# A change to a kernel

A Trainium2 kernel in Tile. Each change is traced through the code before it is run; then its result is given, and at the end why.

## The inputs

From the reference program:

~~~python
D_MODEL = 1024
BATCH = 1
SEQ = 256
DEPTH = 2
MEM_LEN = 256
D_RG = 1024
RG_BLOCKS = 4
RG_BLOCK = D_RG // RG_BLOCKS
RG_C = 8.0
CONV_W = 4
D_ML = 1024
ML_HEADS = 4
ML_HEAD_DIM = D_ML // ML_HEADS
ML_CHUNK = 128
D_XA = 1024
XA_HEADS = 4
XA_HEAD_DIM = D_XA // XA_HEADS
N_BRANCH = 3
N_IN = 2 * D_RG + 2 * D_ML + 2 * ML_HEADS + D_XA + N_BRANCH * D_MODEL
D_FF = 3584
N_EXPERTS = 8
TOP_K = 2
MOE_BLOCK = 128
N_DENSE = (DEPTH + 1) // 2
N_MOE = DEPTH // 2
EPS = 1e-6
DEPTH_2 = 1
GRID_W = 64
DILATED_GROUPS = ((128, 1), (512, 4), (2048, 16))
N_GROUPS_A = len(DILATED_GROUPS)
HEADS_PER_GROUP_A = 8
HEAD_DIM_A = 64
N_HEADS_A = N_GROUPS_A * HEADS_PER_GROUP_A
GROUP_WIDTH_A = HEADS_PER_GROUP_A * HEAD_DIM_A
A_QKV_WIDTH = 3 * N_HEADS_A * HEAD_DIM_A
BAND_BLK = 64
N_HEADS_B = 8
N_KV_B = 2
GQA_GROUP_B = N_HEADS_B // N_KV_B
HEAD_DIM_B = 128
B_Q_WIDTH = N_HEADS_B * HEAD_DIM_B
B_KV_WIDTH = N_KV_B * HEAD_DIM_B
ROPE_THETA = 10000.0
Q_BLOCK = 128
N_BRANCHES = 2
def setup_inputs(seed=0):
    out = dict(first_inputs(seed))
    for name, value in second_inputs(seed + 1).items():
        if name != "x":
            out[name + "_2"] = value
    return out
def setup_inputs(seed=0):
    import zlib
    import numpy as np
    out = dict(_drawn_inputs(seed))
    spreads = {}
    factors = {'rg_b_a': 8.0,
     'rg_b_x': 4.617,
     'ml_b_i': 64.0,
     'mem_norm_g': 7.066,
     'mix_norm_2': 6.999,
     'b_gate_2': 8.0,
     'q_norm_2': 8.0,
     'k_norm_2': 8.0,
     'ffn2_norm_2': 2.901}
    for name, (base, spread) in spreads.items():
        noise = np.random.default_rng([zlib.crc32(name.encode()), seed]).standard_normal(out[name].shape)
        drawn = base * np.exp(spread * noise) if base else spread * noise
        out[name] = jnp.asarray(drawn.astype(out[name].dtype))
    for name, factor in factors.items():
        out[name] = (out[name] * factor).astype(out[name].dtype)
    return out
~~~

## The kernel

This version passes the check below. Parts that the changes do not touch are left out, as marked.

~~~python
import math
from contextlib import ExitStack
import numpy as np
import concourse.bass as bass
import concourse.tile as tile
from concourse import mybir
F32 = mybir.dt.float32
F32R = mybir.dt.float32r
I32 = mybir.dt.int32
U32 = mybir.dt.uint32
AF = mybir.ActivationFunctionType
OP = mybir.AluOpType
AX = mybir.AxisListType
E = mybir.EngineType
P = 128
T = 256
D = 1024
DK = D // P
# ... lines 19 to 26 left out
RAW_BUFS = 4
CHUNK = 2048
SPLIT_BUFS = 3
# ... lines 30 to 63 left out
def _prm_index():
    at, n = {}, 0
    for name, w in PRM_L:
        for l in range(2):
            at[name, l] = n
            n += w
    for name, w in PRM_2:
        at[name] = n
        n += w
    return at, n
CST = [("ident", 128), ("tri", 128), ("cmask", 512), ("iota", 128), ("iota8", 8),
       ("cos", 256), ("sin", 256), ("sel", 512)]
def _cst_index():
    at, n = {}, 0
    for name, w in CST:
        at[name] = (n, w)
        n += w
    return at, n
def _constants():
    at, n = _cst_index()
    c = np.zeros((P, n), np.float32)
    def put(name, a):
        o, w = at[name]
# ... lines 87 to 108 left out
def layout(x):
    f = {k: np.asarray(v) for k, v in x.items()}
    a = {}
    def fm(t):
        return np.ascontiguousarray(t.T.reshape(DK, P, T).transpose(1, 0, 2))
# ... lines 114 to 116 left out
    at, n = _prm_index()
    prm = np.zeros((P, n), np.float32)
    for name, w in PRM_L:
        for l in range(2):
            v = f[name][l]
            if v.ndim == 2:
                v = v.reshape(4, DK, P).transpose(2, 1, 0).reshape(P, 32)
            else:
                v = _feat(v)
            prm[:, at[name, l]:at[name, l] + w] = v
    rp = np.concatenate([np.arange(0, P, 2), np.arange(1, P, 2)])
    for name, w in PRM_2:
# ... lines 129 to 131 left out
        prm[:, at[name]:at[name] + w] = _feat(v)
# ... lines 133 to 136 left out
    a["rw"] = np.ascontiguousarray(f["router_w"][0].reshape(DK, P, 8).transpose(1, 0, 2))
# ... lines 138 to 155 left out
        a["m" + nm] = np.ascontiguousarray(
            w.reshape(8, 2, 4, P, FFB, 512).transpose(0, 4, 1, 3, 2, 5)).reshape(8 * FFB * 2, P, 2048)
    w = f["moe_w2"][0]
    a["mw2"] = np.ascontiguousarray(
        w.reshape(8, FFB, 4, P, 2, 512).transpose(0, 1, 4, 3, 2, 5)).reshape(8 * FFB * 2, P, 2048)
    for i in (1, 2):
        a[f"f{i}w1"], a[f"f{i}w3"] = _ws(f[f"ffn{i}_w1_2"][0]), _ws(f[f"ffn{i}_w3_2"][0])
        a[f"f{i}w2"] = _ws_down(f[f"ffn{i}_w2_2"][0])
    w = f["w_in_2"][0]
    pa = w[:, :4608].reshape(D, 3, 3, 4, 2, 64)
    qk = pa[:, :2].transpose(0, 3, 2, 1, 4, 5).reshape(D, 3072)
    pv = pa[:, 2].reshape(D, 3, 2, 256).transpose(0, 2, 1, 3).reshape(D, 1536)
    gq = w[:, 4608:5632].reshape(D, 8, P)[:, :, rp].reshape(D, 1024)
    gk = w[:, 5632:5888].reshape(D, 2, P)[:, :, rp].reshape(D, 256)
    a["win2"] = _ws(np.concatenate([qk, pv, gq, gk, w[:, 5888:]], 1))
    a["wa2"] = _ws(f["w_branch_a_2"][0])
    a["wb2"] = _ws(f["w_branch_b_2"][0])
    a["wo2"] = _ws(f["w_out_2"][0])
    perm = _perm()
    tab = np.concatenate([f["rel_bias_2"], np.full((1, 24), NEG, np.float32)], 0)
    ti = perm.reshape(2, P)
    bias = np.zeros((8, P, 2, 512), np.float32)
    for g, dil in enumerate((1, 4, 16)):
        for qt in range(2):
            q = ti[qt][:, None]
            k = (perm if g == 0 else ti[qt])[None, :]
            rel = k - q
            ok = (rel % dil == 0) & (np.abs(rel) <= 64 * dil)
            idx = np.where(ok, _buckets(np.where(ok, rel // dil, 0) * dil), 32)
            o, n = ((0, 256), (256, 128), (384, 128))[g]
            bias[:, :, qt, o:o + n] = tab[idx][:, :, g * 8:g * 8 + 8].transpose(2, 0, 1)
    a["bias2"] = bias.reshape(8, P, 1024)
# ... lines 188 to 203 stand in the diff
        self.cst = ctx.enter_context(tc.tile_pool(name="cst", bufs=1))
        self.stream = ctx.enter_context(tc.tile_pool(name="stream", bufs=1))
        self.act = ctx.enter_context(tc.tile_pool(name="act", bufs=1))
        self.ps = ctx.enter_context(tc.tile_pool(name="ps", bufs=1, space=bass.MemoryType.PSUM))
        self.uid = 0
        self.open = {}
    def name(self, s):
        self.uid += 1
        return f"{s}_{self.uid}"
    def psum(self):
        return self.ps.tile([P, 512], F32, name=self.name("ps"), tag="ps", bufs=8)
# ... lines 215 to 229 stand in the diff
        return self.act.tile([P, n], dt, name=self.name("s"), tag=f"s{n}", bufs=16 if n <= 4 else 8 if n <= 16 else 3)
    def run(self, steps, small=False, before=lambda i, j: None):
# ... lines 232 to 250 stand in the diff
            e = flat[ns].shape[-1]
            hi, lo = (self.stream.tile([P, CHUNK], F32R, name=self.name(n), tag=n, bufs=SPLIT_BUFS)[:, :e]
                      for n in ("wh", "wl"))
            for s in parts(ns):
                if small:
                    t = self.t2k()
                    nc.sync.dma_start(t, flat[ns][:, s])
                else:
                    t = raw[ns][:, s]
                nc.scalar.copy(hi[:, s], t)
                self.tt(lo[:, s], t, hi.bitcast(F32)[:, s], OP.subtract)
            split.append((hi, lo))
            if not small:
                raw[ns] = None
        holds, n = [], 0
        for s in steps:
            if s.hold:
                holds.append(n)
            n += len(s.chunks)
        used = 0
        for s in steps:
            if s.hold:
                holds.pop(0)
            need = used + len(s.chunks)
            look = min(len(flat), need + s.look - 1, *holds[:1]) if s.chunks else 0
            load()
            while ns < look:
                do_split()
                ns += 1
                load()
            got = split[used:need]
            for i in range(used, need):
                split[i] = None
            used = need
            s.fn(*got)
    def mm3(self, out, lh, ll, rh, rl, first, last):
        mm = self.nc.tensor.matmul
        mm(out, lh, rh, start=first, stop=False)
        mm(out, lh, rl, start=False, stop=False)
        mm(out, ll, rh, start=False, stop=last)
    def tt(self, out, a, b, op=OP.mult):
        self.nc.vector.tensor_tensor(out=out, in0=a, in1=b, op=op)
    def stt(self, out, a, s, b, op0, op1):
        self.nc.vector.scalar_tensor_tensor(out, a, s, b, op0=op0, op1=op1)
    def ts(self, out, a, s1, s2=None, op0=OP.mult, op1=None):
        if op1 is None:
            self.nc.vector.tensor_scalar(out, a, s1, None, op0=op0)
        else:
            self.nc.vector.tensor_scalar(out, a, s1, s2, op0=op0, op1=op1)
# ... lines 300 to 305 stand in the diff
        else:
            self.actf(hi, src, AF.Identity, scale=scale)
            self.stt(lo, src, scale, hi.bitcast(F32), OP.mult, OP.subtract)
    def split_pair(self, src, hi, lo, scales):
        halves = [slice(m * T, (m + 1) * T) for m in range(2)]
# ... lines 311 to 317 stand in the diff
        return x
    def rsqrt(self, src, n, scale):
        w = self.small(6 * n)
        v, vh, y, a = (w[:, i * n:(i + 1) * n] for i in range(4))
        ti = self.small(n, I32)
        self.ts(v, src, scale, EPS, OP.mult, OP.add)
        self.ts(ti, v.bitcast(I32), 1, None, OP.logical_shift_right)
        self.ts(vh, v, -0.5)
        self.ts(ti, ti, -1.0, float(0x5F3759DF), OP.mult, OP.add)
        cur = ti.bitcast(F32)
        for _ in range(3):
            self.tt(a, cur, cur)
            self.tt(a, a, vh)
            self.stt(y, a, 1.5, cur, OP.add, OP.mult)
            cur = y
        return y
    def rows(self, col):
        p = self.psum()
        for t in range(2):
            self.nc.tensor.transpose(p[:, t * P:(t + 1) * P], col[:, t:t + 1].to_broadcast([P, P]), self.ident)
        return p[:, :T]
    def sumsq(self, m, src, acc):
        if m == 0:
            self.actf(acc, src, AF.Square)
        else:
            s = self.t1k()
            self.actf(s, src, AF.Square)
            self.tt(acc, acc, s, OP.add)
    def cols(self, acc, p, o=0):
        for t in range(2):
            self.nc.tensor.matmul(p[:, o + t:o + t + 1], acc[:, t * P:(t + 1) * P], self.ones[:, 0:1],
                                  start=True, stop=True)
    def rstd_cols(self, acc):
        p = self.psum()
        self.cols(acc, p)
        return self.rsqrt(p[:, :2], 2, 1.0 / D)
    def rstd_rows(self, acc):
        p = self.rows(self.rstd_cols(acc))
        r = self.t1k()
        self.nc.scalar.copy(r, p)
        return r
    def zmm(self, w, x, nk=DK):
        hi, lo = w
        p = self.psum()
        for k in range(nk):
            for m in range(2):
                o = k * 256 + m * P
                self.mm3(p[:, m * T:(m + 1) * T], hi[:, o:o + P], lo[:, o:o + P],
                         self.fx(x, k, 0), self.fx(x, k, 1), k == 0 and m == 0, k == nk - 1 and m == 1)
        return p
    def wide(self, w, x, p, m=0, nk=DK, cols=256, koff=0, first=True, last=True):
        hi, lo = w
        for k in range(nk):
# ... lines 371 to 377 stand in the diff
            if not z:
                self.nc.tensor.matmul(p[:, :T], lo[:, o:o + P], xh, start=False, stop=False)
        return p
    def zfold(self, w, x, out, nk=DK):
        for m in range(2):
            p = self.wide(w, x, self.psum(), m, nk)
            o = out[:, m * T:(m + 1) * T]
            self.nc.scalar.copy(o, p[:, T:])
            self.tt(o, p[:, :T], o, OP.add)
        return out
    @staticmethod
    def fx(x, k, i):
        return x[k // 2][i][:, (k % 2) * T:(k % 2 + 1) * T]
    @staticmethod
    def f2(tiles, k):
        return tiles[k // 2][:, (k % 2) * T:(k % 2 + 1) * T]
    def zmm_tok(self, w, x):
        hi, lo = w
        p = self.psum()
        for t in range(2):
            for k in range(DK):
                xh = self.fx(x, k, 0)[:, t * P:(t + 1) * P]
                xl = self.fx(x, k, 1)[:, t * P:(t + 1) * P]
                self.mm3(p[:, t * T:(t + 1) * T], xh, xl, hi[:, k * T:(k + 1) * T], lo[:, k * T:(k + 1) * T],
                         k == 0, k == DK - 1)
        return p
    def prm(self, name, l=None, i=0, n=1, half=False):
        at = self.prm_at[name if l is None else (name, l)]
        return (self.prmh_t if half else self.prm_t)[:, at + i:at + i + n]
    def c(self, name):
        o, w = self.cst_at[name]
        return self.cst_t[:, o:o + w]
    def setup(self):
# ... lines 411 to 415 left out
        self.memt = [self.half("mem") for _ in range(4)]
        self.X = self.cst.tile([P, DK, T], F32, name="X")
# ... lines 418 to 431 left out
    def late_setup(self):
# ... lines 433 to 439 left out
        self.rw = self.cst.tile([P, DK, 8], F32, name="rw")
# ... lines 441 to 448 left out
        nc.scalar.copy(z[:, 0:P], self.ident)
        nc.scalar.copy(z[:, T + P:], self.ident)
        nc.scalar.copy(self.pad, z.rearrange("p (a t) -> p a t", a=2))
        self.softplus()
    def log1p_exp_neg(self, e, out, tmp):
# ... lines 454 to 458 left out
        self.ts(out, s2, 1.0 / 17, 1.0 / 15, OP.mult, OP.add)
# ... lines 460 to 462 left out
        self.stt(out, out, 2.0, s, OP.mult, OP.mult)
    def softplus(self):
# ... lines 465 to 470 left out
        self.ts(a, lam, -1.0, 0.0, OP.mult, OP.max)
# ... lines 472 to 476 left out
    def norm_scaled(self, g, rs):
        hs = []
        for j in range(4):
            t = self.t2k()
            self.tt(t.rearrange("p (k t) -> p k t", k=2), self.X_pair(j), rs[:, None, :].to_broadcast([P, 2, T]))
            hs.append(self.pair())
# ... lines 483 to 491 left out
    def normalized(self, es, sums):
        r = self.small(len(es))
        self.nc.vector.reciprocal(r, sums)
        for i, e in enumerate(es):
            self.ts(e, e, r[:, i:i + 1])
    def mixer(self, l):
        nc, A = self.nc, self.A
        S = {}
        steps = []
        def step(chunks, fn):
            return Step(chunks, fn)
        wz = lambda i, c: A[f"wz{l}"][4 * i + c]
        def mem_prep():
            g = self.prm("mem_norm_g", l, 0, 8)
            S["mem"] = [self.pair() for _ in range(4)]
            for j in range(4):
                self.split_pair(self.memt[j], *S["mem"][j], [g[:, 2 * j + m:2 * j + m + 1] for m in range(2)])
        def mem_sq():
            self.macc = self.t1k()
            for m in range(DK):
# ... lines 512 to 515 left out
        def mem_rows():
            self.mrow = self.cst.tile([P, T], F32, name="mrow")
            nc.scalar.copy(self.mrow, self.rows(self.mcol))
        def x_sq():
            for m in range(DK):
# ... lines 521 to 523 left out
        def x_rows():
            self.xrow = self.t1k()
            nc.scalar.copy(self.xrow, self.rows(self.xcol))
        def x_norm():
            S["h"] = self.norm_scaled(self.prm("norm_mix_g", l, 0, 8), self.xrow)
        def kvk(c):
            def fn(w):
                S["mk", c] = self.zmm(w, S["mem"])
            return Step([A[f"wkv{l}"][c]], fn, fine=l == 0 and c == 0)
# ... lines 533 to 539 left out
        def kvv(c):
            def fn(w):
                p = self.zmm_tok(w, S["mem"])
                S["mv", c] = self.pair()
# ... lines 544 to 549 left out
        def gate(b, c):
            def fn(w):
                g = self.zfold(w, S["h"], self.half("g"))
                for m in range(2):
                    s = slice(m * T, (m + 1) * T)
# ... lines 555 to 563 left out
        def xs(h):
            def fn():
# ... lines 566 to 573 left out
                mx, sm = self.small(2), self.small(2)
# ... lines 575 to 577 left out
                for t in range(2):
                    s = slice(t * T, (t + 1) * T)
# ... lines 580 to 594 left out
                        o = t * T + d * P
                        self.mm3(p[:, d * T:(d + 1) * T], vh[:, o:o + P], vl[:, o:o + P],
                                 ph[:, t * T:(t + 1) * T], pl[:, t * T:(t + 1) * T], t == 0, t == 1)
                S["yxa", h] = self.split2k(p)
            return step([], fn)
        def branch(b, c, key, how):
            def fn(w):
                p = self.zmm(w, [S[key, i] for i in range(4)])
                g = S.pop(("g", b, c))
                if how == "first":
                    S["mg", c] = self.half("mg")
                    self.stt(S["mg", c], g, 1.0, p, OP.add, OP.mult)
                else:
                    t = self.t2k()
                    self.stt(t, g, 1.0, p, OP.add, OP.mult)
                    self.tt(S["mg", c], S["mg", c], t, OP.add)
                    if how == "last":
                        S["mgs", c] = self.split2k(S["mg", c], 0.5)
            return step([A[f"wbr{l}"][4 * b + c]], fn)
        def conv(p, c, wn, bn):
            y = self.t2k()
            xs = [p[:, m * T:(m + 1) * T] for m in range(2)]
            os = [y[:, m * T:(m + 1) * T] for m in range(2)]
            for m in range(2):
                self.actf(os[m], xs[m], AF.Identity, scale=self.prm(wn, l, 4 * (2 * c + m) + 3),
                          bias=self.prm(bn, l, 2 * c + m))
            for d in range(1, 4):
                for m in range(2):
                    self.stt(os[m][:, d:], xs[m][:, :T - d], self.prm(wn, l, 4 * (2 * c + m) + 3 - d), os[m][:, d:],
                             OP.mult, OP.add)
            return y
        def uchunk(c):
# ... lines 627 to 635 stand in the diff
                S["c", c] = self.split2k(y)
            return step([wz(2, c)], fn)
        def axchunk(c):
            def fn(w):
                p = self.zmm(w, S["h"])
                y = conv(p, c, "conv_rg_w", "conv_rg_b")
                S["xc", c] = y
                S["xcs", c] = self.split2k(y)
            return step([wz(0, c)], fn)
        def ifgate():
            def fn(w):
                hi, lo = w
                p = self.psum()
                for k in range(DK):
                    o = slice(k * 8, k * 8 + 8)
                    self.mm3(p[:8, :T], hi[:, o], lo[:, o], self.fx(S["h"], k, 0), self.fx(S["h"], k, 1),
                             k == 0, k == DK - 1)
                S["if"] = self.t1k()
                nc.scalar.copy(S["if"][:8, :], p[:8, :T])
            return step([A[f"wif{l}"][0]], fn)
        def ifcols():
            def fn():
                x = S.pop("if")
                p = self.psum()
                for t in range(2):
                    nc.tensor.transpose(p[:, t * 8:t * 8 + 8], x[:8, t * P:(t + 1) * P], self.ident[:8, :8])
                z = self.small(16)
                for t in range(2):
                    self.tt(z[:, t * 8:t * 8 + 8], p[:, t * 8:t * 8 + 8], self.bif[:, l * 8:l * 8 + 8], OP.add)
                zv = z.rearrange("p (t g) -> p t g", t=2)
                ig, fg = zv[:, :, 0:4], zv[:, :, 4:8]
                w = self.small(40)
# ... lines 668 to 672 left out
                self.stt(lf, fg, 0.0, lf, OP.min, OP.subtract)
                S["ig"], S["lf"] = ig, w[:, 24:32]
            return step([], fn)
        def ifcum():
            def fn():
# ... lines 678 to 683 left out
                B, q = self.small(8), self.small(8)
                self.tt(B, p[:, :8], lf, OP.add)
                self.tt(q.rearrange("p (t g) -> p t g", t=2), S.pop("ig"), B.rearrange("p (t g) -> p t g", t=2),
                        OP.subtract)
                S["B"], S["ps"] = B, q
            return step([], fn)
        def ifrows():
            def fn():
                p = self.psum()
                for i, x in enumerate((S["ps"], S.pop("B"))):
# ... lines 694 to 698 left out
                nc.vector.tensor_tensor_scan(R, self.ones4, p[:4, :T], 0.0, op0=OP.mult, op1=OP.max)
# ... lines 700 to 705 left out
        def ifem():
            def fn():
# ... lines 708 to 711 left out
                S["em"] = self.small(8)
                nc.vector.tensor_copy(S["em"], p[:, :8])
            return step([], fn)
        def mq(h):
            def fn(w):
                hi, lo = w
                ch, cl = S.pop(("c", h))
                uh, ul = S.pop(("u", h))
                for i, key in enumerate(("q", "k")):
                    p = self.psum()
                    for m in range(2):
                        for k in range(2):
                            o = (i * 2 + k) * 256 + m * P
                            s = slice(k * T, (k + 1) * T)
                            self.mm3(p[:, m * T:(m + 1) * T], hi[:, o:o + P], lo[:, o:o + P], ch[:, s], cl[:, s],
# ... lines 727 to 729 left out
                for t in range(2):
                    for k in range(2):
                        o = (4 + k) * 256
                        s = slice(k * T + t * P, k * T + (t + 1) * P)
                        self.mm3(p[:, t * T:(t + 1) * T], uh[:, s], ul[:, s], hi[:, o:o + 256], lo[:, o:o + 256],
# ... lines 735 to 737 left out
        def ms(h):
            def fn():
# ... lines 740 to 745 left out
                for t in range(2):
                    for d in range(2):
                        o = d * T + t * P
                        s = slice(d * T, (d + 1) * T)
# ... lines 750 to 753 left out
                for t in range(2):
                    s = slice(t * T, (t + 1) * T)
                    self.stt(arg[:, s], p2[:, :T], S["ps"][:, t * 4 + h:t * 4 + h + 1], cm[:, s], OP.add, OP.min)
# ... lines 757 to 760 left out
        def mn(h):
            def fn():
# ... lines 763 to 769 left out
                for d in range(2):
                    for t in range(2):
                        o = t * T + d * P
                        s = slice(t * T, (t + 1) * T)
                        self.mm3(p[:, d * T:(d + 1) * T], vh[:, o:o + P], vl[:, o:o + P], wh[:, s], wl[:, s],
                                 t == 0, t == 1)
                S["den", h] = self.small(2)
                self.stt(S["den", h], pd[:, :2], -1.0, S["em"].rearrange("p (t g) -> p t g", t=2)[:, :, h],
                         OP.mult, OP.max)
# ... lines 779 to 781 left out
                self.stt(y, S.pop(("o", h)), 1.0, p, OP.add, OP.mult)
# ... lines 783 to 788 left out
        def mc(h):
            def fn():
                p = self.psum()
                self.cols(S.pop(("sq", h)), p)
                r, v = S.pop(("den", h)), self.small(2)
                self.tt(v, p[:, :2], r)
                self.tt(v, v, r)
                S["rml", h] = self.small(2)
                self.tt(S["rml", h], self.rsqrt(v, 2, 0.25 / 256), r)
            return step([], fn)
        def mnorm(h):
            def fn():
                if True:
# ... lines 802 to 805 left out
                    S["yml", h] = self.pair()
                    self.split_pair(y, *S["yml", h], [self.prm("ml_norm_g", l, 2 * h + m, half=True) for m in range(2)])
            return step([], fn)
        def rgw(cc):
            def fn(w):
                hi, lo = w
                for bl in range(2):
# ... lines 813 to 815 left out
                    for g, bn in enumerate(("rg_b_a", "rg_b_x")):
                        p = self.psum()
                        for m in range(2):
                            for k in range(2):
                                o = ((bl * 2 + g) * 2 + k) * 256 + m * P
                                s = slice(k * T, (k + 1) * T)
                                self.mm3(p[:, m * T:(m + 1) * T], hi[:, o:o + P], lo[:, o:o + P],
                                         xh[:, s], xl[:, s], k == 0, k == 1)
                        t = self.t2k()
                        for m in range(2):
                            s = slice(m * T, (m + 1) * T)
# ... lines 827 to 831 left out
                    for m in range(2):
                        s = slice(m * T, (m + 1) * T)
# ... lines 834 to 837 left out
                    self.ts(E, E, 0.5, 0.5, OP.mult, OP.add)
                    self.stt(tr, t, -1.0, E, OP.add, OP.mult)
                    self.stt(E, tr, 2.0, E, OP.add, OP.mult)
                    x = S.pop(("xc", j))
                    self.stt(x, ti, 1.0, x, OP.add, OP.mult)
                    self.tt(x, x, E)
                    self.stt(E, t, 1.0, E, OP.add, OP.mult)
                    S["ab", j] = E, x
            return step([A[f"wrg{l}"][cc]], fn)
        def rgscan():
            def fn():
                for j in range(4):
                    self.actf(S["t", j], S["t", j], AF.Sqrt, scale=-1.0)
                for j in range(4):
# ... lines 852 to 854 left out
                    for m in range(2):
                        s = slice(m * T, (m + 1) * T)
                        nc.vector.tensor_tensor_scan(t[:, s], a[:, s], b[:, s], 0.0, op0=OP.mult, op1=OP.add)
                    S["hrg", j] = t
            return step([], fn)
        def aychunk(c):
            def fn(w):
# ... lines 862 to 864 left out
                nc.scalar.copy(y, p)
                self.ts(q, q, 0.044715, 1.0, OP.mult, OP.add)
                self.tt(q, q, y)
                self.actf(q, q, AF.Tanh, scale=GELU_C)
                self.stt(y, q, 1.0, y, OP.add, OP.mult)
                S["gel", c] = y
            return step([wz(1, c)], fn)
        def yrg(c):
            def fn():
                y = S.pop(("gel", c))
                self.stt(y, y, 0.5, S.pop(("hrg", c)), OP.mult, OP.mult)
# ... lines 876 to 887 left out
        if l == 0:
            seq = [plain(mem_prep), kvk(0), kvk(1), plain(mem_sq), kvk(2), plain(x_sq), plain(mem_norm), plain(x_cols), kvk(3),
                   plain(mem_rows), plain(x_rows), kvk2(0), kvk2(1), kvv(0), plain(x_norm), kvk2(2), kvk2(3), kvv(1),
                   plain(self.late_setup), kvv(2), kvv(3), plain(free_mem), qxa(0), qxa(1), xs(0)]
        else:
            seq = [kvk(0), kvk2(0), plain(x_cols), kvv(0), plain(x_rows), kvk(1), kvk2(1), plain(x_norm), kvv(1),
                   kvk(2), kvk2(2), kvv(2), qxa(0), kvk(3), kvk2(3), qxa(1), xs(0), kvv(3), plain(free_mem)]
        seq += [ifgate(),
# ... lines 896 to 900 left out
        seq += [ogate(0), yrg(2), uchunk(0), yrg(3), gate(0, 0), ifem(),
# ... lines 902 to 906 left out
        seq += [branch(1, c, "yml", "last") for c in range(4)]
        return seq, wout, mem_prep
# ... lines 909 to 921 left out
    def ffn_post(self, g):
        S = {"h": []}
        def post(m):
            if m == 0:
                self.new_acc()
            if m % 2 == 0:
                S["h"].append(self.pair())
# ... lines 929 to 935 left out
    def ffn(self, name, nff, S, alpha, post):
# ... lines 937 to 939 left out
        seq = []
        def cols():
            S["col"] = self.rstd_cols(self.acc)
        def rows():
            S["rs"] = self.t1k()
            self.nc.scalar.copy(S["rs"], self.rows(S["col"]))
# ... lines 946 to 950 left out
        def mid(j):
# ... lines 952 to 958 left out
            self.stt(s, th, 1.0, s, OP.add, OP.mult)
# ... lines 960 to 962 left out
        def down(m, h):
            def fn(w):
                if h == 0:
                    S["pd"] = self.psum()
                self.wide(w, H, S["pd"], nk=nk, cols=P, koff=h * nk, first=h == 0, last=h == 1)
                if h == 1:
                    x, p = self.xm(m), S.pop("pd")
                    for i in range(2):
                        self.stt(x, p[:, i * T:(i + 1) * T], alpha, x, OP.mult, OP.add)
# ... lines 972 to 974 left out
        seq += [up(1, 0), up(3, 0), Step([], cols), up(1, 1), up(3, 1), Step([], rows), mids[0], mids[1]]
        for j in range(2, n):
            seq += [up(1, j), up(3, j), mids[j]]
        for m in range(DK):
            seq += [down(m, 0), down(m, 1)]
        return seq
    def moe_post(self):
        S = {"xg": []}
        g = self.prm("norm_ffn_g", 1, 0, 8)
        def post(m):
            if m == 0:
                self.new_acc()
            if m % 2 == 0:
                S["xg"].append(self.half("xg"))
            self.sumsq(m, self.xm(m), self.acc)
            self.actf(self.f2(S["xg"], m), self.xm(m), AF.Identity, scale=g[:, m:m + 1])
        return S, post
    def moe_logits(self, S, c):
        def fn():
# ... lines 994 to 996 left out
            if c % 2 == 0:
                S["xT", c // 2] = [self.psum() for _ in range(2)]
            for k in (2 * c, 2 * c + 1):
                for t in range(2):
                    x = self.f2(S["xg"], k)[:, t * P:(t + 1) * P]
                    nc.tensor.matmul(S["lg"][:, t * 8:t * 8 + 8], x, self.rw[:, k, :], start=k == 0 and t == 0,
                                     stop=k == DK - 1 and t == 1)
            for k in (2 * c, 2 * c + 1):
                for t in range(2):
                    x = self.f2(S["xg"], k)[:, t * P:(t + 1) * P]
                    nc.tensor.transpose(S["xT", k // 4][t][:, (k % 4) * P:(k % 4 + 1) * P], x, self.ident)
        return Step([], fn)
    def moe_route(self, S):
# ... lines 1010 to 1022 left out
        for t in range(2):
            s = slice(8 * t, 8 * t + 8)
            self.stt(lt[:, s], p[:, s], rs[:, t:t + 1], self.rb, OP.mult, OP.add)
# ... lines 1026 to 1028 left out
        for t in range(2):
            s = slice(8 * t, 8 * t + 8)
            a = 8 * t
            self.ts(m1[:, s], self.c("iota8"), i8f[:, a:a + 1], None, OP.is_equal)
            self.stt(mk[:, s], self.c("iota8"), i8f[:, a + 1:a + 2], m1[:, s], OP.is_equal, OP.add)
# ... lines 1034 to 1046 left out
        x = [[None] * 2 for _ in range(2)]
# ... lines 1048 to 1050 left out
        for t in range(2):
            s = slice(8 * t, 8 * t + 8)
            a = 8 * t
            d, e, g1, g2 = (g12[:, 4 * t + i:4 * t + i + 1] for i in range(4))
            self.tt(d, v8[:, a + 1:a + 2], v8[:, a:a + 1], OP.subtract)
            self.actf(e, d, AF.Exp)
            self.ts(g1, e, 1.0, None, OP.add)
            nc.vector.reciprocal(g1, g1)
            self.tt(g2, g1, e)
            self.ts(gm[:, s], m1[:, s], g1, None, OP.mult)
            self.tt(m2[:, s], mk[:, s], m1[:, s], OP.subtract)
            self.stt(gm[:, s], m2[:, s], g2, gm[:, s], OP.mult, OP.add)
        gs = self.cst.tile([P, 2, 16], F32R, name="gs")
        for t in range(2):
            s = slice(8 * t, 8 * t + 8)
            self.split(gm[:, s], gs[:, t, 0:8], gs[:, t, 8:16])
        R["gs"] = gs
        R["x"] = x
        return R
    def moe_pass(self, R, base, tail=None):
        nc, A = self.nc, self.A
        S = {}
        def prep(pr):
            def fn():
                sel = self.pair()[0]
                pos, mk = R["pos"], R["mk"]
                io = self.c("iota")
                for t in range(2):
                    for j in range(2):
                        e = 2 * pr + j
                        o = sel[:, t * T + j * P:t * T + (j + 1) * P]
                        if base:
                            sh = self.small(1)
                            self.ts(sh, pos[:, t * 8 + e:t * 8 + e + 1], -float(base), None, OP.add)
                        else:
# ... lines 1086 to 1092 stand in the diff
                    for i in range(2):
                        for t in range(2):
                            nc.tensor.matmul(p[:, i * T:(i + 1) * T], x[t][q][i][:, o:o + P],
                                             sel[:, t * T:(t + 1) * T], start=t == 0, stop=t == 1)
                    nc.scalar.copy(xg[k], p)
                for j in range(2):
                    e = 2 * pr + j
                    S["xg", e] = xg
                    p = self.psum()
                    for t in range(2):
                        s = sel[:, t * T + j * P:t * T + (j + 1) * P]
                        nc.tensor.matmul(p[:, :T], s, self.pad[:, t, :], start=t == 0, stop=t == 1)
                    for t in range(2):
                        s = sel[:, t * T + j * P:t * T + (j + 1) * P]
                        nc.tensor.matmul(p[:, T:T + 16], s, R["gs"][:, t, :], start=t == 0, stop=t == 1)
                    st = self.t1k(F32R)
                    nc.scalar.copy(st, p[:, :T])
                    gt = self.small(1)
                    gh = self.small(1)
                    nc.vector.tensor_copy(gh, p[:, T + 8 + e:T + 9 + e])
                    self.tt(gt, p[:, T + e:T + e + 1], gh, OP.add)
                    S["st", e], S["gt", e] = st, gt
            return Step([], fn)
        def up(e, f, i, kh):
            def fn(w):
                hi, lo = w
                j = e % 2
                xg = S["xg", e]
                if kh == 0:
                    S["pu", i] = self.psum()
                p = S["pu", i]
                for k in range(4):
                    kk = kh * 4 + k
                    xh = xg[kk][:, j * P:(j + 1) * P]
                    xl = xg[kk][:, T + j * P:T + (j + 1) * P]
                    o = slice(k * 512, (k + 1) * 512)
                    self.mm3(p, xh, xl, hi[:, o], lo[:, o], kk == 0, kk == DK - 1)
                if kh == 1 and i == 0:
                    S["th"] = self.t2k()
                    self.actf(S["th"], p, AF.Tanh, scale=0.5)
                    self.stt(S["th"], S["th"], 1.0, p, OP.add, OP.mult)
# ... lines 1134 to 1146 left out
        def down(e, f, n):
            def fn(w):
                hi, lo = w
# ... lines 1150 to 1152 left out
                for k in range(4):
                    s = slice(k * P, (k + 1) * P)
                    o = slice(k * 512, (k + 1) * 512)
                    self.mm3(S["y", n], hh[:, s], hl[:, s], hi[:, o], lo[:, o], f == 0 and k == 0,
# ... lines 1157 to 1159 left out
            return Step([A["mw2"][(e * FFB + f) * 2 + n]], fn, fine=(e, f) == (N_EXP - 1, FFB - 1))
# ... lines 1161 to 1168 left out
                        nc.tensor.matmul(p[:, m * T:(m + 1) * T], yh[:, o:o + P], st, start=True, stop=False)
                        nc.tensor.matmul(p[:, m * T:(m + 1) * T], yl[:, o:o + P], st, start=False, stop=True)
                    self.tt(self.X_pair(c), self.X_pair(c), p.rearrange("p (m t) -> p m t", m=2), OP.add)
                    if e == N_EXP - 1 and tail:
                        tail(c)
            return Step([], fn)
        seq = []
        if base:
            for e in range(N_EXP):
                if e % 2 == 0:
                    seq.append(prep(e // 2))
                for f in range(FFB):
                    seq += [up(e, f, 0, 0), up(e, f, 0, 1), up(e, f, 1, 0), up(e, f, 1, 1), tr(e, f),
                            down(e, f, 0), down(e, f, 1)]
                seq.append(scatter(e))
            return seq
        seq.append(prep(0))
        prev = None
        for e in range(N_EXP):
            for f in range(FFB):
                seq += [up(e, f, 0, 0), up(e, f, 0, 1)]
                if prev:
                    seq.append(tr(*prev))
                seq += [up(e, f, 1, 0)]
                if f == 1 and e:
                    seq.append(scatter(e - 1))
                if f == 3 and e % 2 and e < N_EXP - 1:
                    seq.append(prep((e + 1) // 2))
                seq += [up(e, f, 1, 1)]
                if prev:
                    seq += [down(*prev, 0), down(*prev, 1)]
                prev = (e, f)
# ... lines 1201 to 1206 stand in the diff
        gf, g1 = self.prm("final_norm_g", None, 0, 8), self.prm("ffn1_norm_2", None, 0, 8)
        natural = lambda m: self.X[:, m, :].rearrange("p (a c r) -> p r c a", c=4, r=4)
        permuted = lambda t: t.rearrange("p (r c a) -> p r c a", r=4, c=4)
        def tail(c):
            if c == 0:
                S["x"] = [self.half("x") for _ in range(4)]
                S["acc"] = [self.t1k() for _ in range(2)]
            S["h"].append(self.pair())
            for m in (2 * c, 2 * c + 1):
                self.actf(permuted(self.f2(S["x"], m)), natural(m), AF.Identity, scale=gf[:, m:m + 1])
            self.split_pair(S["x"][c], *S["h"][c], [g1[:, m:m + 1] for m in (2 * c, 2 * c + 1)])
        def squares():
            for m in range(DK):
                for acc, src, view in ((S["acc"][0], natural(m), permuted), (S["acc"][1], self.f2(S["x"], m), lambda t: t)):
                    s = self.t1k() if m else acc
                    self.actf(view(s), src, AF.Square)
                    if m:
                        self.tt(acc, acc, s, OP.add)
        def cols():
            squares()
            p = self.psum()
            for i in range(2):
                self.cols(S["acc"][i], p, 2 * i)
            S["c"] = self.small(4)
            r, v = S["c"][:, 0:2], S["c"][:, 2:4]
            self.ts(r, self.rsqrt(p[:, 0:2], 2, 1.0 / D), 1.0)
            self.tt(v, p[:, 2:4], r)
            self.tt(v, v, r)
            self.tt(v, self.rsqrt(v, 2, 1.0 / D), r)
        def rows():
            r = S.pop("c")
            S["rs"] = self.t1k()
            self.nc.scalar.copy(S["rs"], self.rows(r[:, 2:4]))
# ... lines 1240 to 1245 left out
    def mixer2(self, S):
        nc, A = self.nc, self.A
        win = A["win2"]
        def x_cols():
            S["col"] = self.small(2)
            self.ts(S["col"], self.rstd_cols(self.acc), 1.0)
        def x_rows():
            S["rs"] = self.t1k()
            nc.scalar.copy(S["rs"], self.rows(S["col"]))
# ... lines 1255 to 1259 left out
        def scaled_tok(p, r=True):
            if r:
                x = self.pair()
                self.split_pair(p, *x, [S["col"][:, t:t + 1] for t in range(2)])
            else:
                x = self.half("v")
                for t in range(2):
                    s = slice(t * T, (t + 1) * T)
                    self.actf(x[:, s], p[:, s], AF.Identity, scale=S["col"][:, t:t + 1])
            return x
        def qk(hp, g):
            def fn(w):
                p = scaled(self.zmm(w, S["h"]), self.half("qk") if g else None)
                q, k = p[:, :T], p[:, T:]
                if g == 0:
                    S["qk", hp, g] = self.pair()
# ... lines 1276 to 1290 left out
        def ds(h):
            hp, off = h // 2, 64 * (h % 2)
            r = slice(off, off + 64)
            def fn():
                b = [self.t2k() for _ in range(2)]
                for t in range(2):
                    nc.gpsimd.dma_start(b[t], A["bias2"][h, :, t * 512:(t + 1) * 512])
                hi, lo = S["qk", hp, 0]
                sm = self.small(2)
                mx = self.small(2)
                es = []
                for t in range(2):
                    p = self.psum()
                    q = slice(t * P, (t + 1) * P)
                    k = slice(T + t * P, T + (t + 1) * P)
                    self.mm3(p[:, :T], hi[r, q], lo[r, q], hi[r, T:], lo[r, T:], True, True)
# ... lines 1307 to 1318 left out
        def dt(h):
            def fn():
# ... lines 1321 to 1329 left out
                hi, lo = self.split2k(p0)
                t = self.t2k()
                nc.scalar.copy(t, p1)
                S["p", h] = hi, lo, t
            return Step([], fn)
        def dv(h):
            hp, off = h // 2, 64 * (h % 2)
            r = slice(off, off + 64)
            def fn():
# ... lines 1339 to 1342 left out
                for kb in range(2):
                    s = slice(kb * T, (kb + 1) * T)
                    v = slice(kb * T + o, kb * T + o + P)
                    self.mm3(p[:, :T], vh[:, v], vl[:, v], ph[:, s], pl[:, s], kb == 0, False)
                for t in range(2):
                    for g in range(2):
                        v = slice(t * T + o, t * T + o + P)
# ... lines 1350 to 1352 left out
                if h % 4 == 0:
                    S["oa", hp // 2] = self.pair()
                hi, lo = S["oa", hp // 2]
                s = slice((hp % 2) * T, (hp % 2 + 1) * T)
                self.split(p[r, :T], hi[r, s], lo[r, s])
            return Step([], fn)
        def rope(p, g):
            a, b = self.t2k(), self.t2k()
            self.actf(a, p, AF.Identity, scale=g)
            nc.scalar.copy(b[0:64], a[64:128])
            nc.scalar.copy(b[64:128], a[0:64])
# ... lines 1364 to 1380 left out
        def gk3():
            def fn():
                a, r = S["gk"], S.pop("gkc")
                for j in range(2):
                    s = slice(j * T, (j + 1) * T)
# ... lines 1386 to 1397 left out
        def gq2(c):
            def fn():
# ... lines 1400 to 1402 left out
                S["gs", c] = self.small(4)
                self.ts(S["gs", c], self.rsqrt(pc[:, :4], 4, 1.0 / 128), 128.0 ** -0.5)
            return Step([], fn)
        def gs(h):
            c, j, hk = h // 2, h % 2, h // 4
            def fn():
# ... lines 1409 to 1411 left out
                for t in range(2):
                    o = j * T + t * P
                    s = slice(hk * T, (hk + 1) * T)
                    self.mm3(p[:, t * T:(t + 1) * T], qh[:, o:o + P], ql[:, o:o + P], kh[:, s], kl[:, s], True, True)
                mx, sm = self.small(2), self.small(2)
                sc = S["gs", c][:, 2 * j:2 * j + 2]
                nc.vector.tensor_reduce(mx, p.rearrange("p (t m) -> p t m", t=2), axis=AX.X, op=OP.max)
                self.stt(mx, mx, -1.0, sc, OP.mult, OP.mult)
                e = self.t2k()
                for t in range(2):
                    s = slice(t * T, (t + 1) * T)
# ... lines 1423 to 1431 left out
        def gpv(h):
            hk = h // 4
            def fn():
# ... lines 1435 to 1437 left out
                for kb in range(2):
                    s = slice(kb * T, (kb + 1) * T)
                    o = kb * T + hk * P
                    self.mm3(p[:, :T], vh[:, o:o + P], vl[:, o:o + P], ph[:, s], pl[:, s], kb == 0, kb == 1)
                if h % 2 == 0:
                    S["ob", h // 2] = self.pair()
                hi, lo = S["ob", h // 2]
                s = slice((h % 2) * T, (h % 2 + 1) * T)
                self.split(p[:, :T], hi[:, s], lo[:, s])
            return Step([], fn)
        def gate(b, c):
            def fn(w):
                g = self.zfold(w, S["h"], self.half("g"))
                scaled(g, g)
                for m in range(2):
                    s = slice(m * T, (m + 1) * T)
# ... lines 1454 to 1457 left out
        def branch(b, c):
            def fn(w):
# ... lines 1460 to 1463 left out
                if b == 0:
                    S["mg", c] = self.half("mg")
                    self.stt(S["mg", c], g, 1.0, p, OP.add, OP.mult)
                else:
                    self.stt(g, g, 1.0, p, OP.add, OP.mult)
# ... lines 1469 to 1477 left out
        seq = [vv(0, 0, False), Step([], x_cols), vv(0, 1, False), Step([], x_rows), vvs(0, 0), vvs(0, 1), vv(0, 2),
# ... lines 1479 to 1485 left out
        for h in range(2, 8):
            seq += [fill.pop(0), gpv(h - 1), gt(h)]
            if h < 7:
                seq.append(gs(h + 1))
        seq += [fill.pop(0), gpv(7)] + fill
        seq += [branch(1, c) for c in range(4)]
        return seq, wout
    def last_post(self, m):
        self.norm_post(m)
        if m == 0:
            self.y = [self.half("y") for _ in range(4)]
# ... lines 1497 to 1506 left out
    def reload_mem(self):
        self.memt = [self.half("mem") for _ in range(4)]
        for j in range(4):
            self.load_mem(j)
    def build(self, upto=99):
# ... lines 1512 to 1514 left out
        steps = []
        seq, wout, _ = self.mixer(0)
        f0, post0 = self.ffn_post(self.prm("norm_ffn_g", 0, 0, 8))
        steps += seq + [wout(c, post0) for c in range(4)]
        if upto > 1:
            ff = self.ffn("f0", D_FF, f0, 1.0, self.norm_post)
            seq, wout, prep = self.mixer(1)
            steps += ff[:-16] + [st(self.reload_mem)] + ff[-16:-6] + [st(prep)] + ff[-6:]
        if upto > 2:
            S, post = self.moe_post()
            steps += seq
            for c in range(4):
                steps += [wout(c, post)] + ([self.moe_logits(S, c - 1)] if c else [])
        if upto > 3:
# ... lines 1529 to 1535 left out
            def more():
                cnt = nc.values_load(R["cnt"][0:1, 0:1], min_val=0, max_val=T)
                with self.tc.If(cnt > SLOTS, label="overflow"):
                    self.run(self.moe_pass(R, SLOTS), small=True)
            steps += [st(cols), self.moe_logits(S, 3), st(route)]
            steps += [Step([], more, hold=True)] + self.moe_pass(R, 0, tail)
        if upto > 4:
            hm, postm = self.ffn_post(self.prm("mix_norm_2", None, 0, 8))
            steps += self.ffn("f1", D_FF2, f1, 0.5, postm)
        if upto > 5:
            seq, wout = self.mixer2(hm)
            f2, post2 = self.ffn_post(self.prm("ffn2_norm_2", None, 0, 8))
            steps += seq + [wout(c, post2) for c in range(4)]
        if upto > 6:
            steps += self.ffn("f2", D_FF2, f2, 0.5, self.last_post)
        self.run(steps, before=self.first_loads)
# ... lines 1552 to 1558 left out
def kernel(**inputs):
# ... lines 1560 to 1567 left out
    out = nc.dram_tensor("out", (P, DK, T), F32, kind="ExternalOutput").ap()
# ... lines 1569 to 1576 left out
~~~

## The check

Each version is built for the chip and then run in the instruction-level simulator with its race detector on. The run must end, and the outputs must be finite and agree with the reference within bounds. A version can fail by a data race, a semaphore race, a deadlock, NaN or inf, wrong values, a read of memory that it has not written, or a refusal by the build. The simulator fills memory that was never written with NaN and refuses most reads of bytes that still belong to an earlier tile. Tile gives a tile its slot at its first write; tiles of one tag take their slots in the order in which the code first writes them, while other ready work may be reordered; a deadlock over slots is found when the kernel is built.

## Change 1, to the kernel above

~~~diff
--- before.py
+++ after.py
@@ -188,16 +188,34 @@
     return a
 class Step:
     look = LOOK
+    twin = False
     def __init__(self, chunks, fn, fine=False, hold=False):
         self.chunks = chunks
         self.fn = fn
         self.fine = fine
         self.hold = hold
+class Half:
+    def __init__(self, t, i):
+        self.t, self.i = t, i
+    def __getitem__(self, at):
+        p, s = at
+        a, z = s.start or 0, s.stop or 2 * T
+        o = a // T * T + self.i * T
+        return self.t[p, a + o:z + o]
+    def all(self):
+        return self.t.rearrange("p (k h t) -> p k h t", k=2, h=2)[:, :, self.i, :]
 class HL(tuple):
     def __new__(cls, t):
-        x = tuple.__new__(cls, (t[:, 0, :], t[:, 1, :]))
+        x = tuple.__new__(cls, (Half(t, 0), Half(t, 1)))
         x.t = t
         return x
+class Twin:
+    def __init__(self, tiles):
+        self.tiles = tiles
+    def __getitem__(self, at):
+        s = at[1]
+        i = s.start // 1024
+        return self.tiles[i][:, s.start - i * 1024:s.stop - i * 1024]
 class Kernel:
     def __init__(self, tc, A, out, ctx):
         self.tc, self.nc, self.A, self.out = tc, tc.nc, A, out
@@ -215,15 +233,15 @@
     def t2k(self):
         return self.act.tile([P, 512], F32, name=self.name("a"), tag="a", bufs=10)
     def t4k(self, dt):
-        return self.act.tile([P, 2, 512], dt, name=self.name("d"), tag="d", bufs=18)
+        return self.act.tile([P, 1024], dt, name=self.name("d"), tag="d", bufs=18)
     def pair(self):
         return HL(self.t4k(F32R))
     def half(self, key):
         t = self.open.pop(key, None)
         if t is None:
             t = self.open[key] = self.t4k(F32)
-            return t[:, 0, :]
-        return t[:, 1, :]
+            return t[:, 0:512]
+        return t[:, 512:1024]
     def t1k(self, dt=F32):
         return self.act.tile([P, 256], dt, name=self.name("b"), tag="b", bufs=6)
     def small(self, n, dt=F32):
@@ -232,19 +250,26 @@
         nc = self.nc
         flat = [c for s in steps for c in s.chunks]
         fine = [s.fine for s in steps for c in s.chunks]
+        twin = [s.twin for s in steps for c in s.chunks]
         raw, split = [], []
         ns = 0
         def parts(i):
             e = flat[i].shape[-1]
-            w = 512 if small or fine[i] else CHUNK
+            w = 512 if small or fine[i] else 1024 if twin[i] else CHUNK
             return [slice(o, min(o + w, e)) for o in range(0, e, w)]
         def load():
-            while not small and len(raw) < min(len(flat), ns + RAW_BUFS):
-                ap = flat[len(raw)]
+            while not small and len(raw) < len(flat):
+                i = len(raw)
+                if twin[ns:i].count(twin[i]) >= (1 if twin[i] else RAW_BUFS):
+                    break
+                ap = flat[i]
                 e = ap.shape[-1]
-                t = self.stream.tile([P, 2048], F32, name=self.name("w"), tag="w", bufs=RAW_BUFS)[:, :e]
-                for j, s in enumerate(parts(len(raw)) if fine[len(raw)] else [slice(0, e)]):
-                    before(len(raw), j)
+                if twin[i]:
+                    t = Twin([self.t4k(F32) for _ in range(2)])
+                else:
+                    t = self.stream.tile([P, 2048], F32, name=self.name("w"), tag="w", bufs=RAW_BUFS)[:, :e]
+                for j, s in enumerate(parts(i) if fine[i] or twin[i] else [slice(0, e)]):
+                    before(i, j)
                     nc.sync.dma_start(t[:, s], ap[:, s])
                 raw.append(t)
         def do_split():
@@ -300,6 +325,8 @@
     def actf(self, out, a, f, scale=1.0, bias=0.0, **kw):
         self.nc.scalar.activation(out, a, f, bias=bias, scale=scale, **kw)
     def split(self, src, hi, lo, scale=None):
+        if isinstance(hi, Half):
+            src, hi, lo = src.rearrange("p (k t) -> p k t", k=2), hi.all(), lo.all()
         if scale is None:
             self.nc.scalar.copy(hi, src)
             self.tt(lo, src, hi.bitcast(F32), OP.subtract)
@@ -311,7 +338,7 @@
         for s, c in zip(halves, scales):
             self.actf(hi[:, s], src[:, s], AF.Identity, scale=c)
         for s, c in zip(halves, scales):
-            self.stt(lo[:, s], src[:, s], c, hi.bitcast(F32)[:, s], OP.mult, OP.subtract)
+            self.stt(lo[:, s], src[:, s], c, hi[:, s].bitcast(F32), OP.mult, OP.subtract)
     def split2k(self, src, scale=None):
         x = self.pair()
         self.split(src, *x, scale)
@@ -371,7 +398,7 @@
             o = k * cols + m * P
             a, z = first and k == 0, last and k == nk - 1
             xh = self.fx(x, koff + k, 0)
-            xb = x[(koff + k) // 2].t[:, :, ((koff + k) % 2) * T:((koff + k) % 2 + 1) * T]
+            xb = x[(koff + k) // 2].t[:, ((koff + k) % 2) * 512:((koff + k) % 2 + 1) * 512]
             if z:
                 self.nc.tensor.matmul(p[:, :T], lo[:, o:o + P], xh, start=False, stop=False)
             self.nc.tensor.matmul(p, hi[:, o:o + P], xb, start=a, stop=z)
@@ -627,9 +654,10 @@
             def fn(w):
                 p = self.zmm(w, S["h"])
                 uh, ul = S["u", c] = self.pair()
-                nc.scalar.copy(uh, p)
+                p3 = p.rearrange("p (k t) -> p k t", k=2)
+                nc.scalar.copy(uh.all(), p3)
                 y = conv(p, c, "conv_ml_w", "conv_ml_b")
-                self.tt(ul, p, uh.bitcast(F32), OP.subtract)
+                self.tt(ul.all(), p3, uh.all().bitcast(F32), OP.subtract)
                 th = self.t2k()
                 self.actf(th, y, AF.Tanh, scale=0.5)
                 self.stt(y, th, 1.0, y, OP.add, OP.mult)
@@ -1086,7 +1114,7 @@
                             sh = pos[:, t * 8 + e:t * 8 + e + 1]
                         self.ts(o, io, sh, mk[:, t * 8 + e:t * 8 + e + 1], OP.is_equal, OP.mult)
                 x = R["x"]
-                xg = [h for _ in range(DK // 2) for h in self.pair()]
+                xg = [t[:, i * 512:(i + 1) * 512] for t in [self.t4k(F32R) for _ in range(DK // 2)] for i in range(2)]
                 for k in range(DK):
                     p = self.psum()
                     q, o = k // 4, (k % 4) * P
@@ -1201,6 +1229,8 @@
         seq += [tr(*prev), down(*prev, 0), down(*prev, 1), scatter(N_EXP - 1)]
         for s in seq:
             s.look = SPLIT_BUFS
+        for i, s in enumerate([s for s in seq if s.chunks]):
+            s.twin = i % 5 == 4 and 4 < i < 320
         return seq
     def second_start(self):
         S = {"h": []}
~~~

### Trace

1. The hunks in order.
- `Step` gains `twin = False`. New `Half` and `Twin`; `HL` now holds two `Half` views and `x.t`.
- `t4k` goes from `[P, 2, 512]` to `[P, 1024]`, tag `d`, bufs 18. `half` slices 0:512 and 512:1024.
- `run`: `twin` list, `parts` width 1024 for a twin, a new bound in `load`, raw weights of a twin in two `d` tiles instead of one `w` tile.
- `split` turns to 3-D views for a `Half`; `split_pair` slices before its bitcast.
- `wide`: `xb` becomes a contiguous 512-column slice.
- `uchunk`: copy and subtract through `all()` and `p3`.
- `prep`: `xg` built from raw `t4k(F32R)` halves.
- `moe_pass`: marks `s.twin = i % 5 == 4 and 4 < i < 320`.

2. Layout of `Half`. `o = a // T * T + self.i * T`, result `t[p, a + o:z + o]`. For 0:256, i=0 gives 0:256 and i=1 gives 256:512. For 256:512, i=0 gives 512:768 and i=1 gives 768:1024. For 384:512, i=1, o=512, giving 896:1024. `all()` with k=2, h=2 addresses k*512 + i*256 + t, the same bytes. The two agree for any slice inside one 256-column block. A slice across the blocks would take lo bytes for hi, so each printed slice needs a test.

3. Does any printed reader cross a block? `fx` takes `(k % 2) * T` blocks. `mq` uses `k*T:(k+1)*T` and `k * T + t * P`, width 128. `mn` uses `t * T + d * P`, width 128. `ds` uses `hi[r, T:]`: start 256, stop None becomes 512, giving 512:768 for hi. Its `hi[r, q]` is 128 wide inside block 0. `gs` and `gpv` use T blocks, `j * T + t * P` (width 128) or `kb * T + hk * P`. `prep` writes `sel` at `t * T + j * P` and reads T or P pieces. The gather reads `x[t][q][i][:, o:o + P]` with o in {0, 128, 256, 384}. None crosses.

4. Which lines use a whole half? `split2k` reaches `split` with `Half` operands; there `hi` and `lo` become `[P, 2, 256]` and so does `src`. The later `hi.bitcast(F32)` therefore acts on an access pattern, not on the `Half` class, which has no `bitcast`. `dv` and `gpv` call `split` with `hi[r, s]` or `hi[:, s]`, already access patterns, so `isinstance` is false and `src` stays 2-D. `gs` in `moe_route` is a plain tile. `uchunk` is rewritten to `uh.all()`. `split_pair` now writes `hi[:, s].bitcast(F32)`, which avoids bitcast on `Half`.

5. Another user of whole 512 columns was `xg[k]` in `prep`: `nc.scalar.copy(xg[k], p)` is 512 wide, and `up` reads `xg[kk][:, T + j * P:...]` as the low part. On `Half` that copy would have failed; the new line gives plain 512-column slices, two per tile, four tiles, eight entries. All eight are written by the k loop before `up`.

6. `wide`: old `xb` was `[P, 2, 256]`, hi then lo. New `xb` for k%2=1 is `t[:, 512:1024]`, which is hi of block 1 then lo of block 1. Product columns 0:256 and 256:512 of PSUM are unchanged, 512 fp32 in one bank. `xh` is 256 wide and matches `p[:, :T]`.

7. Operands. The strided views are unit step inside 256-column runs on one partition range, with dim 0 stepping one row, as the Trainium skill's SBUF page requires of an engine operand. The subtracts with a PSUM `p` still have one PSUM input; the other is SBUF.

8. `load` by hand. With no twins, `twin[ns:i].count(False)` is i - ns, so the bound is the old `ns + RAW_BUFS`. In the MoE pass, with moe-relative indices and ns=0: 0..3 load and 4 stops at count 4. At ns=4: 4..7. At ns=5: 8 loads (5,6,7 give 3), then 9 is a twin with count 0 and loads, then 10 sees 5,6,7,8 and stops. At ns=9: 9 still unsplit; 10..13 are loaded, and 14 is a twin with count 1, so it stops. At ns=10: 14 loads. So at most four `w` tiles and one twin are unsplit. When `do_split` runs at ns, `raw[ns]` exists, because the window `twin[ns:ns]` is empty and always admits it.

9. Twin bytes: MoE chunks are `[P, 2048]`. `parts` gives 0:1024 and 1024:2048; `Twin.__getitem__` maps them to tile 0, 0:1024 and tile 1, 0:1024. The DMA writes both pieces and `do_split` reads the same two pieces, so nothing unwritten is read. The `fine` down steps are the last two chunks, 334 and 335 if `FFB` is 7, beyond 320. Even a fine twin's 512 pieces would stay inside one tile.

10. Can `d` run out of 18 slots? Worst printed place is `prep` at odd e, f=3. `R["x"]` is four tiles if each entry is one pair, old `xg` 4, new `xg` 4, `sel` 1, the previous `tr` output 1 if it is one pair, and a twin 2: 16. The fillers of `x` and the body of `tr` are left out, so the shares of those two are inferred from `hh`, `hl` and `x[t][q][i]`. `scatter` comes at f=1, when only one `xg` set is live: 4 + 4 + 1 + 2 plus its own pairs, well below 18. Does a second twin overlap the first? Chunk 14 is allocated only after chunk 9's split has been issued, so its wait is on earlier work. That closes the cycle on these counts.

11. The ends. The `more` step has `hold=True`, and at that point ns does not exceed moe index 0, so only chunks 0..3 are ahead and no twin enters the `If`. The run inside it is `small`; `load` does nothing there, and the `base` return comes before `s.twin` is set. The last twin is 319, split long before `tail` asks for the `x` halves and `h` pairs in `scatter(N_EXP - 1)`. Space is unchanged: 1024 fp32 is 4096 bytes per `d` tile, as before.

12. Ordering of DMA and splits on the reused `d` slots comes from tile tracking: both raw tiles are ordinary pool tiles with every access through their slices, and no hand-made semaphore appears.

13. Weighing: no fault found in the printed lines. The riskiest new access is the twin taking two `d` slots ahead of its split; the bound `>= (1 if twin[i] else RAW_BUFS)` and the count of 16 close it. What remains open is a left-out line that hands a whole `Half` to an instruction, or an extra live `d` tile. The forecast is a pass.

Verdict before the run: it passes the check (chance of passing: 82 in 100).

### Result

The version passed the check. It also gave the right result on a Trainium2 chip.

## Why change 1 passed

A near version deadlocked:

~~~text
DeadlockException: Deadlock detected!
Tile w_3855_22519 (needed by I-22520, InstDMACopy from kernel.py::271) is waiting for a slot of tag 'w' of pool 'stream' (bufs=4); all of that tag's slots are held by w_1321_10506, w_1327_10567, w_1333_10628, w_1341_10680.
Tile d_1372_10968 (needed by I-10967, BassTileConditionalBlock from kernel.py::1566) is waiting for a slot of tag 'd' of pool 'act' (bufs=18); only 6 of that tag's slots are held (by d_1351_10743, d_1352_10744, d_1368_10920, d_1369_10923, d_1370_10926, d_1371_10929), but this control-flow block can't start until as many are free as its body uses.
[cut]
~~~

From that version to this one:

~~~diff
--- before.py
+++ after.py
@@ -259,6 +259,8 @@
             return [slice(o, min(o + w, e)) for o in range(0, e, w)]
         def load():
-            while not small and len(raw) < min(len(flat), ns + RAW_BUFS + 1):
+            while not small and len(raw) < len(flat):
                 i = len(raw)
+                if twin[ns:i].count(twin[i]) >= (1 if twin[i] else RAW_BUFS):
+                    break
                 ap = flat[i]
                 e = ap.shape[-1]
@@ -1229,5 +1231,5 @@
             s.look = SPLIT_BUFS
         for i, s in enumerate([s for s in seq if s.chunks]):
-            s.twin = i % 5 == 4 and not s.fine
+            s.twin = i % 5 == 4 and 4 < i < 320
         return seq
     def second_start(self):
~~~

The place most likely to break is the `tc.If` of `more`. The message gives the rule: the block "can't start until as many are free as its body uses".

The near version's `min(len(flat), ns + RAW_BUFS + 1)` with `i % 5 == 4 and not s.fine` loads MoE chunks 0 to 4 before that hold, and chunk 4 is a twin. The message fits: four `w` slots are held, and six `d` slots. The six are likely the four `R["x"]` tiles (`d_1368` to `d_1371`) and the twin (`d_1351`, `d_1352`). Twelve free slots did not suffice, so the body needs more than 12. The twin is freed only by its split. That split is traced behind the block, and the block's body first writes tiles of the same `wh` and `wl` tags, so neither can go first.

In this version `4 < i` makes chunk 4 an ordinary chunk, and the count over `twin[ns:i]` reaches `RAW_BUFS` at i = 4, so `load` breaks with only 0 to 3 ahead. No twin holds `d` there. If only `R["x"]` is then held, 14 slots are free and the pass shows that enough.

The edit of the mark matters. The new bound with chunk 4 still a twin would admit it (count 0). The old bound with `4 < i` would ask for a fifth `w` tile before the block (not run).

The trace in hindsight. Step 11 decided it: "only chunks 0..3 are ahead and no twin enters the `If`", resting on step 8's stop at chunk 4. Recounted, the window at ns = 0, 4, 5, 9 and 10, the 336 chunks, the last twin 319 and the sum of 16 all hold. 

Step 11 did not weigh how many `d` slots the block demands before it starts, and step 13, which named the twin's two `d` slots as the riskiest point, took the load bound and the loop's count of 16 to close it. Step 10 rested on left-out lines for `R["x"]` and `tr`. The near message, with four consecutive `d` tiles held, likely supports the four for `R["x"]`. The pass settles the doubts about whole `Half` operands and an extra live `d` tile in the build and simulator.

To carry over. When a prefetch starts to borrow slots of a shared tag, list which borrowed tiles are still unread at each conditional block, and check that enough slots are left free for the block to start.
